# A change to a kernel

A Trainium2 kernel in raw Bass. Each change is traced through the code before it is run; then its result is given, and at the end why.

## The inputs

From the reference program:

~~~python
D_MODEL = 1024
BATCH = 1
SEQ = 512
DEPTH = 1
HEAD_DIM = 64
SB_WIDTH = D_MODEL // 2
N_HEADS_SB = SB_WIDTH // HEAD_DIM
DSA_WIDTH = D_MODEL // 2
N_HEADS_DSA = DSA_WIDTH // HEAD_DIM
KV_DIM = HEAD_DIM
IDX_HEADS = 8
IDX_DIM = 64
INDEX_TOPK_MAX = 256
BLOCK_Q = 128
REL_BUCKETS = 32
REL_MAX_DIST = 128
N_EXPERTS = 16
N_GROUPS = 4
EXPERTS_PER_GROUP = N_EXPERTS // N_GROUPS
TOP_K = 2
D_EXPERT = D_MODEL // 2
N_MOD = 6
EPS = 1e-6
IN_SIZES = [SB_WIDTH, SB_WIDTH, SB_WIDTH,
            DSA_WIDTH, KV_DIM, KV_DIM,
            IDX_HEADS * IDX_DIM, IDX_DIM, IDX_HEADS,
            D_MODEL, D_MODEL]
N_IN = int(sum(IN_SIZES))
IN_OFFSETS = [int(o) for o in np.cumsum(IN_SIZES)[:-1]]
kernel_name = "hybrid_stickbreak_dsa_grouped_moe_adaln"
_drawn_inputs = setup_inputs
def setup_inputs(seed: int = 0) -> dict:
    key = jax.random.key(seed)
    ks = jax.random.split(key, 20)
    f32 = jnp.float32
    nrm = lambda k, shape, s: jax.random.normal(k, shape, f32) * s
    return {
        "x": nrm(ks[0], (BATCH, SEQ, D_MODEL), 1.0),
        "c": nrm(ks[1], (BATCH, D_MODEL), 1.0),
        "w_ada": nrm(ks[2], (DEPTH, D_MODEL, N_MOD * D_MODEL), 0.5 * D_MODEL ** -0.5),
        "b_ada": nrm(ks[3], (DEPTH, N_MOD * D_MODEL), 0.02),
        "norm1_g": 1.0 + nrm(ks[4], (DEPTH, D_MODEL), 0.02),
        "w_in": nrm(ks[5], (DEPTH, D_MODEL, N_IN), D_MODEL ** -0.5),
        "q_norm_g": 1.0 + nrm(ks[6], (DEPTH, HEAD_DIM), 0.02),
        "k_norm_g": 1.0 + nrm(ks[7], (DEPTH, KV_DIM), 0.02),
        "rel_bias": nrm(ks[8], (REL_BUCKETS, N_HEADS_DSA), 0.5),
        "w_o_a": nrm(ks[9], (DEPTH, SB_WIDTH, D_MODEL), SB_WIDTH ** -0.5),
        "w_o_b": nrm(ks[10], (DEPTH, DSA_WIDTH, D_MODEL), DSA_WIDTH ** -0.5),
        "w_out": nrm(ks[11], (DEPTH, D_MODEL, D_MODEL), D_MODEL ** -0.5),
        "norm2_g": 1.0 + nrm(ks[12], (DEPTH, D_MODEL), 0.02),
        "router_w": nrm(ks[13], (D_MODEL, N_EXPERTS), D_MODEL ** -0.5),
        "router_b": nrm(ks[14], (N_EXPERTS,), 0.01),
        "w_gate": nrm(ks[15], (DEPTH, N_EXPERTS, D_MODEL, D_EXPERT), D_MODEL ** -0.5),
        "w_up": nrm(ks[16], (DEPTH, N_EXPERTS, D_MODEL, D_EXPERT), D_MODEL ** -0.5),
        "w_down": nrm(ks[17], (DEPTH, N_EXPERTS, D_EXPERT, D_MODEL), D_EXPERT ** -0.5),
    }
def setup_inputs(seed=0):
    import zlib
    import numpy as np
    out = dict(_drawn_inputs(seed))
    spreads = {}
    factors = {'norm1_g': 5.329,
     'q_norm_g': 8.0,
     'k_norm_g': 8.0,
     'rel_bias': 3.441,
     'norm2_g': 3.106,
     'router_b': 3.045}
    for name, (base, spread) in spreads.items():
        noise = np.random.default_rng([zlib.crc32(name.encode()), seed]).standard_normal(out[name].shape)
        drawn = base * np.exp(spread * noise) if base else spread * noise
        out[name] = __import__('jax').numpy.asarray(drawn.astype(out[name].dtype))
    for name, factor in factors.items():
        out[name] = (out[name] * factor).astype(out[name].dtype)
    return out
~~~

## The kernel

This version passes the check below. Parts that the changes do not touch are left out, as marked.

~~~python
from contextlib import ExitStack
import numpy as np
import concourse.bass as bass
from concourse import mybir
F32 = mybir.dt.float32
F32R = mybir.dt.float32r
BF16 = mybir.dt.bfloat16
I32 = mybir.dt.int32
ALU = mybir.AluOpType
ACT = mybir.ActivationFunctionType
AX = mybir.AxisListType
P = 128
D = 1024
S = 512
KD = D // P
NT = S // P
# ... lines 17 to 20 left out
N_EXP = 16
# ... lines 22 to 45 left out
EC = 6
# ... lines 47 to 56 left out
def hybrid_layer(nc, x, c, w_ada, b_ada, norm1_g, w_in, q_norm_g, k_norm_g, rel_bias, w_o_a, w_o_b,
                 w_out, norm2_g, router_w, router_b, w_gate, w_up, w_down, onehot, out):
    mod_d = nc.dram_tensor("mod_scratch", [2, 1, 2 * D], F32, kind="Internal").ap()
# ... lines 60 to 62 left out
    def at(name, shape, dt, kb):
        assert BASE + kb * 1024 + int(np.prod(shape[1:])) * (2 if dt == BF16 else 4) <= 229368
        return nc.alloc_sbuf_tensor_at(name, [P] + shape, dt, offset=BASE + int(kb * 1024))
# ... lines 66 to 72 left out
    hn = at("hn", [NT, D], F32, 128)
    xres = at("xres", [NT, D], F32, 112)
# ... lines 75 to 117 left out
    r_pr = at("r_pr", [NG, EPG], F32, 173.25)
    r_gs = at("r_gs", [NT, GROUPS], F32, 173.5)
    r_best = at("r_best", [NT, GROUPS], F32, 173.5625)
    r_tot = at("r_tot", [NT], F32, 173.625)
# ... lines 122 to 128 stand in the diff
    silu = at("silu", [F_EXP], F32, 178)
    hidT_hi = at("hidT_hi", [4, P], F32R, 180)
    hidT_lo = at("hidT_lo", [4, P], F32R, 198)
    gate2 = at("gate2", [D], F32, 174)
# ... lines 133 to 136 left out
    small = [202.0]
    def tiny(name, shape, dt=F32):
        kb = small[0]
        n = int(np.prod(shape)) * (2 if dt == BF16 else 4)
        small[0] = kb + (n + 31) // 32 * 32 / 1024
        return at(name, shape, dt, kb)
    ident = tiny("ident", [P])
    ones = tiny("ones", [P])
    slot_t = at("slot_t", [NT, N_EXP, 4], F32R, small[0])
    negones = tiny("negones", [P])
# ... lines 147 to 154 stand in the diff
    neg_gt = tiny("neg_gt", [P], BF16)
    iota = tiny("iota", [P])
    c_col = tiny("c_col", [KD])
    sc_col = tiny("sc_col", [KD])
# ... lines 159 to 165 left out
    st = tiny("st", [NT, 10])
# ... lines 167 to 173 left out
    slot_tok = tiny("slot_tok", [N_EXP], I32)
    with ExitStack() as ctx:
        psum = ctx.enter_context(nc.psum_tensor("ps", [P, 8, 512], F32))
        ps = [psum[:, i, :] for i in range(8)]
        zt = [psum[:, 0:2, :], psum[:, 2:4, :]]
        sd = psum[:, 5:7, :]
        def sem(name):
            return ctx.enter_context(nc.semaphore(name))
# ... lines 182 to 218 left out
        N_EARLY = len(chunks)
# ... lines 220 to 224 left out
        mixed, rest = chunks[:N_EARLY], ada_list
        for ch, n in zip(chunks[N_EARLY:], (0, 0, 4, 4, 3, 5, 0, 0)):
            mixed += rest[:n] + [ch]
            rest = rest[n:]
# ... lines 229 to 235 left out
        for half in range(2):
# ... lines 237 to 239 left out
        for half in range(2):
# ... lines 241 to 261 left out
        raw_in = [sem(f"raw_in{i}") for i in range(RAW + 2)]
        chunk_split = sem("chunk_split")
        hi_ready = sem("hi_ready")
        w_used = sem("w_used")
        ld_x = [sem(f"ld_x_tile{i}") for i in range(NT)]
        ld_c, ld_bg, ld_small, ld_rel = (sem(n) for n in ("ld_c", "ld_bias_gain", "ld_small", "ld_rel"))
        ld_toepA, ld_toepB, ld_x2, ld_g1, ld_r2, ld_g2 = (
            sem(n) for n in ("ld_toepA", "ld_toepB", "ld_x2", "ld_gate1", "ld_rows2", "ld_gate2"))
        ld_bada = {part: sem(f"ld_bada{part}") for part in (1, 2)}
        gate_ps, gate_sb, gate_sig = sem("gates_ps"), sem("gates_sb"), sem("gates_sig")
        st_bias, st_mod, st_out = sem("st_bias"), sem("st_mod"), sem("st_out")
        const_ready = sem("const_ready")
        pool_chain = sem("pool_chain")
        dve_chain = sem("dve_chain")
        act_chain = sem("act_chain")
        sc_ready = sem("sc_ready")
        bias_ps, bias_sb = sem("bias_ps"), sem("bias_sb")
        seg_ready = sem("seg_ready")
        evac = [sem("evac_low"), sem("evac_high")]
        early_ok, bg_ps, bg_sb = sem("early_constants"), sem("bias_gain_ps"), sem("bias_gain_sb")
        h_ss, h_sd, h_rows, xT_ps, xT_sb, hT_hi, hT_sp = (
            sem(n) for n in ("h_ss", "h_sd", "h_rows", "xT_ps", "xT_sb", "hT_hi", "hT_sp"))
        mod1_ps, mod1_sb, h_full = (sem(n) for n in ("mod1_ps", "mod1_sb", "h_full"))
        qk_var, qk_sd, qk_norm = sem("qk_var"), sem("qk_sd"), sem("qk_norm")
        z_ps, z_soft, sp_ready, s_ps, a_ready = (
            sem(n) for n in ("z_ps", "z_soft", "sp_ready", "s_ps", "a_ready"))
        oa_ps, oa_hi, oa_sp = sem("oa_ps"), sem("oa_hi"), sem("oa_sp")
        side_ps, side_sb = sem("side_ps"), sem("side_sb")
        score_ok, score_cut = sem("score_ok"), sem("score_cut")
        mask_ready = sem("mask_ready")
        l_ps, l_sb, p_exp, p_norm, pT_ps, pT_sb = (
            sem(n) for n in ("l_ps", "l_sb", "p_exp", "p_norm", "pT_ps", "pT_sb"))
        ob_ps, ob_hi, ob_sp = sem("ob_ps"), sem("ob_hi"), sem("ob_sp")
        merged_ok, m_hi, m_sp = sem("merged_ok"), sem("m_hi"), sem("m_sp")
        x1_ready, h2_ss, h2_base, h2_sd, h2_rs, h2_rows, st_rows = (
            sem(n) for n in ("x1_ready", "h2_ss", "h2_base", "h2_sd", "h2_rs", "h2_rows", "st_rows"))
# ... lines 298 to 310 stand in the diff
                ("ka", 1, True), ("ada2", 1, None), ("qi", 0, True), ("va", 1, False)]
        for half in range(2):
            SEGS += [(f"oa{half}", 0, True), (f"ob{half}", 1, True)]
        SEGS += [("wo0", 0, False), ("wo1", 1, False)]
        seg_at = {name: n for n, (name, _, _) in enumerate(SEGS)}
        def seg_done(name, m):
            return 4 * seg_at[name] + m + 1
        def half_before(name):
            half = SEGS[seg_at[name]][1]
# ... lines 320 to 351 left out
        def _(sp):
            sp.dma_start(c_col[:, :], c[0].rearrange("(k p) -> p k", p=P),
                         allow_slow_non_contiguous=True).then_inc(ld_c, 16)
            def load(n):
# ... lines 356 to 359 left out
                for a, b, src in pieces:
                    sp.dma_start(cols(raw[r], a, b, nk), src).then_inc(raw_in[r], 16)
# ... lines 362 to 372 left out
            def stage_loads(X, e, b, first_):
                z0 = 0 if first_ else 10 - 6 * b
# ... lines 375 to 413 left out
        def _(pool):
# ... lines 415 to 445 left out
            pool.dma_start(qkg[:, 0:DH], q_norm_g.partition_broadcast(P).rearrange("p a d -> p (a d)")).then_inc(ld_small, 16)
            pool.dma_start(qkg[:, DH:2 * DH], k_norm_g.partition_broadcast(P).rearrange("p a d -> p (a d)")).then_inc(ld_small, 16)
            pool.dma_start(rw[:, :, :], router_w.rearrange("(k p) e -> p k e", p=P)).then_inc(ld_small, 16)
            pool.dma_start(rb[:, :], router_b.partition_broadcast(P)).then_inc(ld_small, 16)
            pool.wait_ge(hT_sp, 4)
            for part in (1, 2):
                link(pool.memset(acc[part % 2][:, :], 0.0))
                pool.dma_start(acc[part % 2][0:1, :], b_ada[:, part * 2 * D:(part + 1) * 2 * D]).then_inc(ld_bada[part], 16)
# ... lines 454 to 459 left out
            pool.dma_start(mod_d[0], modrow[0:1, :]).then_inc(st_mod, 16)
            pool.wait_ge(evac[1], half_before("ada2") + 4)
            pool.dma_start(mod_d[1], modrow[0:1, :]).then_inc(st_mod, 16)
# ... lines 463 to 474 left out
            pool.wait_ge(st_mod, 32)
            pool.dma_start(xres[:, :, :], x[0].rearrange("(t p) d -> p t d", p=P)).then_inc(ld_x2, 16)
            pool.dma_start(gate1[:, :], mod_d[0][:, 0:D].partition_broadcast(P).rearrange("p a d -> p (a d)")).then_inc(ld_g1, 16)
            pool.wait_ge(ob_ps, 2 * NT)
# ... lines 479 to 484 stand in the diff
                pool.dma_start(ov[:, tt], xres[:, tt]).then_inc(st_x1, 16)
                pool.wait_ge(h2_rows, tt + 1)
                pool.dma_start(rows_d.rearrange("(t p) d -> p t d", p=P)[:, tt], hn[:, tt]).then_inc(st_rows, 16)
            pool.wait_ge(r_ps, NT)
            pool.dma_start(gate2[:, :], mod_d[1][:, D:2 * D].partition_broadcast(P).rearrange("p a d -> p (a d)")).then_inc(ld_g2, 16)
            pool.wait_ge(st_x1, 16 * NT)
            def scatter(X):
                pool.wait_ge(y_sb, 2 * X + 2)
                if X:
                    pool.wait_ge(scat, 16 * X)
# ... lines 495 to 506 stand in the diff
                for X in range(X0, X0 + N_EXP, 2):
                    if X > X0:
                        scatter(X - 2)
                    if X + 2 < X0 + N_EXP:
                        fetch(X + 2)
                        fetch(X + 3)
                    if X > X0:
                        scatter(X - 1)
                scatter(X0 + N_EXP - 2)
                scatter(X0 + N_EXP - 1)
# ... lines 517 to 520 left out
            with pool.If(more > 0):
                for p in range(1, PASSES):
                    expert_pass(p * N_EXP)
                pool.wait_ge(scat, 16 * PASSES * N_EXP)
            pool.wait_ge(scat, 16 * N_EXP)
        @block.tensor
        def _(pe):
# ... lines 528 to 536 left out
            def seg(name, X, between=None):
# ... lines 538 to 541 left out
                for ci, n in enumerate(raws):
# ... lines 543 to 545 left out
                    for m in range(4):
                        for k in range(4):
                            kk = 4 * ci + k
# ... lines 549 to 702 left out
            def gates_to(end):
                while n_fill[0] < min(end, 128):
                    t = n_fill[0]
                    n_fill[0] += 1
                    b, kk = t // 8, t % 8
# ... lines 708 to 748 left out
            def turn(p):
# ... lines 750 to 810 left out
            def logit_bias():
# ... lines 812 to 816 left out
            def router(tt, k0=0, k1=KD):
# ... lines 818 to 822 left out
                elif k0 == 0:
                    pe.wait_ge(x1T_act, 4)
                    pe.wait_ge(x1_ready, 5)
# ... lines 826 to 834 left out
            def out_cols(m, ci, k0, k1):
                split_ready(wo1[ci])
                for k in range(k0, k1):
                    kk = 4 * ci + k
                    last = three(bank("wo1", m)[:, :], tuple(x_[:, kk, P * m:P * m + P] for x_ in H),
                                 wpart(w_of[wo1[ci]], k, 0, 512), kk == 0, kk == KD - 1)
                if k1 == 4:
                    if ci:
                        last.then_inc(seg_ready, 1)
# ... lines 844 to 871 left out
                      stop=False, skip_group_check=True)
            for tt in range(NT):
                last = pe.matmul(pos[:, N_EXP * (tt + 1):].rearrange("p (t e) -> p t e", e=N_EXP), ones[:, :],
# ... lines 875 to 904 stand in the diff
                for k in range(4):
                    kk = 4 * (cc % 2) + k
                    m = three(ps[cc // 2][:, :], (hgT_hi[:, b, kk, :], hgT_lo[:, b, kk, :]),
# ... lines 908 to 918 stand in the diff
                        for k in range(2):
                            f = 2 * h + k
                            a = D * k + 512 * n
                            m = three(ps[5 + n][:, :], (hidT_hi[:, f, :], hidT_lo[:, f, :]),
                                      (e_hi[s_][:, a:a + 512], e_lo[s_][:, a:a + 512]), f == 0, f == 3)
                    m.then_inc(e_used, 1)
            def turn_hid(X):
                pe.wait_ge(hid_ok, X + 1)
                for f in range(4):
                    t = pe.transpose(ps[4][:, P * f:P * f + P], silu[:, P * f:P * f + P], ident[:, :])
                t.then_inc(hidT_ps, 1)
            def stage(X, e, b, first_, last_, more_=True):
# ... lines 931 to 960 stand in the diff
                    stage(X0 + q * 2, q * 2, 0, False, False)
# ... lines 962 to 974 stand in the diff
            n_chain = [0]
            def link(ins):
                n_chain[0] += 1
# ... lines 978 to 992 left out
            for tt in range(NT):
                act.wait_ge(ld_x[tt], 16)
                act.activation(junk1[tt % 2][:, :], xres[:, tt, :], ACT.Square, accum_out=st[:, tt, 0:1]).then_inc(h_ss, 1)
                act.wait_ge(h_ss, tt + 1)
                act.activation(st[:, tt, 1:2], st[:, tt, 0:1], ACT.Sqrt, bias=epsc[:, 0:1], scale=1.0 / D).then_inc(h_sd, 1)
            raws = [n for n in range(N_RAW) if n in w_of]
            todo = iter(raws)
            def x_copy(k, src):
                act.activation(xT[:, k, :], ps[src][:, :], ACT.Copy).then_inc(xT_sb, 1)
            def h_high(u):
                act.wait_ge(mod1_sb, u + 1)
                for k in PARTS[u]:
                    src = xT[:, k, :] if k else ps[0][:, :]
                    if k:
                        act.wait_ge(xT_sb, KD - 1)
                    act.activation(hfull[:, k % 4, :], src, ACT.Identity, bias=mod1[:, 0, k:k + 1],
                                   scale=mod1[:, 1, k:k + 1]).then_inc(h_full, 1)
                    act.wait_ge(h_full, k + 1)
                    act.activation(act_hi[:, k, :], hfull[:, k % 4, :], ACT.Copy).then_inc(hT_hi, 1)
# ... lines 1012 to 1025 left out
            def seg_copy(name, dst, scale=1.0):
                half = SEGS[seg_at[name]][1]
# ... lines 1028 to 1129 left out
            def exps(p):
# ... lines 1131 to 1133 left out
                for r in range(2):
                    c_ = 2 * (p % 2) + r
                    act.activation(lrow[p % 2][:, r, 0:w], lrow[p % 2][:, r, 0:w], ACT.Exp, scale=-1.0,
                                   bias=nmax[:, c_:c_ + 1],
# ... lines 1138 to 1149 left out
            def ob_high(n):
                i, g = n // 2, n % 2
                act.wait_ge(ob_ps, n + 1)
                act.activation(obT[0][:, 2 * g:2 * g + 2, P * i:P * i + P],
                               ps[6][:, 0:2 * P].rearrange("p (e s) -> p e s", e=2), ACT.Copy).then_inc(ob_hi, 1)
# ... lines 1155 to 1175 left out
            def merge_high(k):
                act.wait_ge(merged_ok, k + 1)
                act.wait_ge(gate_ps, 16)
                act.activation(act_hi[:, k, :], g_a[:, k, :], ACT.Copy).then_inc(m_hi, 1)
# ... lines 1180 to 1186 left out
            def square(half, tt):
                n = 4 * half + tt
                act.wait_ge(x1_ready, n + 1)
                if n:
                    act.wait_ge(h2_ss, n)
                act.activation(junk[:, :], xres[:, tt, 512 * half:512 * half + 512], ACT.Square,
                               accum_out=st[:, tt, 2 + half:3 + half]).then_inc(h2_ss, 1)
            def deviation(tt):
                act.wait_ge(h2_ss, NT + tt + 1)
                act.wait_ge(h2_base, 1)
                act.activation(st[:, tt, 5:6], st[:, tt, 3:4], ACT.Sqrt, bias=st[:, tt, 4:5], scale=1.0 / D
                               ).then_inc(h2_sd, 1)
            def x1_copy(half, tt):
                n = 4 * half + tt
                act.wait_ge(x1T_ps, n + 1)
                if half and tt >= 2:
# ... lines 1203 to 1211 stand in the diff
                if not isinstance(z, int) or z >= E_SPL:
                    act.wait_ge(e_used, z - E_SPL + 1)
                elif z < 3:
                    act.wait_ge(*used[N_W - 3 + z])
                else:
                    act.wait_ge(h2_rows, NT)
                    act.wait_ge(r_ps, NT)
                    act.wait_ge(st_x1, 16 * NT)
                act.activation(e_hi[s_][:, :], e_raw[r][:, :], ACT.Copy).then_inc(e_top, 1)
# ... lines 1221 to 1223 left out
            high_e(0, 0, 1)
            for tt in range(NT):
                x1_copy(0, tt)
            for tt in range(NT - 1):
# ... lines 1228 to 1256 stand in the diff
                nz, nz0 = EC * X + 4, 4 + 6 * b
                high_e(z + 3, z0 + 3, Y + 1)
                if not first_:
                    high_e(z + 4, z0 + 4, Y + 1)
                act.wait_ge(e_used, z + 2)
                if not isinstance(X, int) or X >= 1:
                    act.wait_ge(hidT_ps, X)
                act.activation(silu[:, :], ps[0][:, :], ACT.Silu).then_inc(silu_ok, 1)
# ... lines 1265 to 1290 stand in the diff
                    stage(X0 + q * 2, Y0 + q, 0, False, False)
                    stage(X0 + q * 2 + 1, Y0 + q, 1, False, False)
                stage(X0 + N_EXP - 2, Y0 + N_EXP // 2 - 1, 0, False, False)
                stage(X0 + N_EXP - 1, Y0 + N_EXP // 2 - 1, 1, False, True)
            expert_pass(0, 0)
# ... lines 1296 to 1302 left out
        def _(dve):
# ... lines 1304 to 1308 left out
            def low(n):
# ... lines 1310 to 1314 left out
                dve.tensor_tensor(lo, r, hi.bitcast(F32), ALU.subtract).then_inc(chunk_split, 1)
            def ada_step(n):
# ... lines 1317 to 1322 left out
                dve.scalar_tensor_tensor(out=a, in0=raw[raw_slot[n]][:, :], scalar=sc_col[:, k:k + 1], in1=a,
                                         op0=ALU.mult, op1=ALU.add).then_inc(chunk_split, 1)
# ... lines 1325 to 1332 left out
            for tt in range(NT):
                dve.wait_ge(h_sd, tt + 1)
                link(dve.reciprocal(st[:, tt, 1:2], st[:, tt, 1:2]))
                dve.tensor_scalar(xres[:, tt, :], xres[:, tt, :], st[:, tt, 1:2], None, ALU.mult).then_inc(h_rows, 1)
# ... lines 1337 to 1530 left out
            def gated(name):
                half, k = int(name[2]), {"a": 0, "b": 1}[name[1]]
                dve.wait_ge(gate_sig, 2 * half + k + 1)
                for m in range(4):
                    j = 4 * half + m
                    dve.wait_ge(seg_ready, seg_done(name, m))
                    t = (g_a, g_b)[k][:, j, :]
                    dve.tensor_tensor(t, bank(name, m)[:, :], t, ALU.mult).then_inc(evac[k], 1)
                    if k:
                        dve.wait_ge(evac[1], half_before(name) + m + 1)
                        dve.tensor_tensor(g_a[:, j, :], g_a[:, j, :], t, ALU.add).then_inc(merged_ok, 1)
# ... lines 1542 to 1556 left out
            def residual(half, m):
                name = f"wo{half}"
                dve.wait_ge(seg_ready, seg_done(name, m))
                t = etmp[m % 2][:, :]
                a = slice(512 * half, 512 * half + 512)
                dve.tensor_tensor(t, bank(name, m)[:, :], gate1[:, a], ALU.mult).then_inc(evac[half], 1)
                dve.wait_ge(evac[half], half_before(name) + m + 1)
                dve.tensor_tensor(xres[:, m, a], xres[:, m, a], t, ALU.add).then_inc(x1_ready, 1)
            def prepare():
                dve.wait_ge(ld_r2, 48)
                link(dve.scalar_tensor_tensor(out=amp2c[:, :], in0=sc2c[:, :], scalar=1.0, in1=g2c[:, :], op0=ALU.add,
                                              op1=ALU.mult))
# ... lines 1569 to 1576 stand in the diff
            def logit(tt):
                dve.wait_ge(r_ps, tt + 1)
                dve.wait_ge(h2_rs, tt + 1)
                src = ps[4][:, 0:N_EXP] if tt == 3 else ps[3][:, N_EXP * tt:N_EXP * tt + N_EXP]
                link(dve.scalar_tensor_tensor(out=comb[:, tt, :], in0=src, scalar=st[:, tt, 5:6], in1=lbias[:, :],
                                              op0=ALU.mult, op1=ALU.add))
                dve.tensor_reduce(nmax[:, tt:tt + 1], comb[:, tt, :], AX.X, ALU.max, negate=True).then_inc(r_lg, 1)
# ... lines 1584 to 1592 left out
            dve.tensor_scalar(st[:, :, 4:5], st[:, :, 2:3], 1.0 / D, EPS, ALU.mult, ALU.add).then_inc(h2_base, 1)
            def low_e(z, zi):
                r, s_ = zi % E_RAW, zi % E_SPL
# ... lines 1596 to 1620 stand in the diff
                mine = v.unsqueeze(3).broadcast_to([P, n, EPG, EPG])
                other = v.unsqueeze(2).broadcast_to([P, n, EPG, EPG])
                dve.tensor_tensor(r_gt[:, 0:n], other, mine, ALU.is_gt)
# ... lines 1624 to 1627 left out
                link(dve.tensor_reduce(dst, r_gt[:, 0:n], AX.X, ALU.add))
# ... lines 1629 to 1636 left out
            dve.tensor_tensor(pr, r_top[:, :, :], bestb, ALU.mult).then_inc(r_sel, 1)
# ... lines 1638 to 1643 left out
            dve.tensor_tensor(slot_t[:, :, :, 2], wts, slot_t[:, :, :, 1].bitcast(F32), ALU.subtract).then_inc(tab_ok, 1)
# ... lines 1645 to 1649 left out
            link(dve.tensor_tensor(posm[:, :, :], posm[:, :, :], counts[:, :].unsqueeze(1).broadcast_to([P, NT, N_EXP]),
                                   ALU.add))
            rank = r_gt[:, :, :, :].rearrange("p a b c -> p (a b c)")[:, 0:NT * N_EXP].rearrange("p (t e) -> p t e", t=NT)
            link(dve.tensor_tensor(rank, ps[5][:, 0:NT * N_EXP].rearrange("p (t e) -> p t e", t=NT), posm[:, :, :],
                                   ALU.subtract))
            link(dve.tensor_tensor(rank, rank, comb[:, :, :], ALU.mult))
            link(dve.tensor_tensor(posm[:, :, :], posm[:, :, :], rank, ALU.add))
# ... lines 1657 to 1675 stand in the diff
                    dve.wait_ge(scat, 16 * X)
                for n in range(2):
# ... lines 1678 to 1692 stand in the diff
                nz, nz0 = EC * X + 4, 4 + 6 * b
                if not first_ and not second_:
                    scaled(X - 2, e - 2, b)
                low_e(z + 3, z0 + 3)
                if b == 0 and more_:
                    pick(X + 2, e + 2)
                if not first_:
                    low_e(z + 4, z0 + 4)
                    low_e(z + 5, z0 + 5)
                low_e(nz, nz0)
                dve.wait_ge(silu_ok, X + 1)
                dve.wait_ge(e_used, z + 4)
# ... lines 1705 to 1752 stand in the diff
                    dve.wait_ge(hg_ps, p * (2 * N_EXP))
# ... lines 1754 to 1760 stand in the diff
def kernel(**inputs):
    import concourse.bacc as bacc
    from concourse.bass_utils import run_bass_kernel_spmd
# ... lines 1764 to 1771 left out
~~~

## The check

Each version is built for the chip and then run in the instruction-level simulator with its race detector on. The run must end, and the outputs must be finite and agree with the reference within bounds. A version can fail by a data race, a semaphore race, a deadlock, NaN or inf, wrong values, a read of memory that it has not written, or a refusal by the build. The simulator fills memory that was never written with NaN and refuses most reads of bytes that still belong to an earlier tile. The race detector takes semaphore waits and drains, with what follows from them, as order. Queue order serves between TensorE's matmuls and transposes, except in the row-tile case below; on another engine it does not order a compute instruction's write after an earlier compute instruction's read, whatever the distance. It also counts as data races, when nothing orders them, two engines on one PSUM bank and 32-partition quadrant, reads included; two matmuls from different row tiles of one tiling mode into one bank and quadrant; and two Pool instructions in which different Q7 cores both read or both write the same 16 partitions, the cores being counted from each operand's start partition. A wait on an engine's compute instruction covers its earlier compute instructions. Most reads of SBUF or PSUM bytes last written under another tensor's name are refused, padding included.

## Change 1, to the kernel above

~~~diff
--- before.py
+++ after.py
@@ -122,7 +122,9 @@
     lbias = at("lbias", [N_EXP], F32, 173.65625)
     hgT_hi = at("hgT_hi", [2, KD, P], F32R, 144)
     hgT_lo = at("hgT_lo", [2, KD, P], F32R, 152)
-    hm = at("hm", [2, KD, P], F32, 152)
+    amp2r = at("amp2r", [D], F32, 160)
+    shift2r = at("shift2r", [D], F32, 164)
+    g2r = at("g2r", [D], F32, 148)
     ys = at("ys", [D], F32, 160)
     gx = [at(f"gx{i}", [D], F32, 164 + 4 * i) for i in range(2)]
     sel = [at(f"sel{i}", [NT, P], F32R, (200, 172)[i]) for i in range(2)]
@@ -147,8 +149,8 @@
     negtri = tiny("negtri", [P])
     posm = at("posm", [NT, N_EXP], F32, small[0])
     before = tiny("before", [P])
-    sc2c, sh2c, g2c, amp2c, nsh2c = (at(n, [KD], F32, small[0] + i / 32)
-                                     for i, n in enumerate(("sc2c", "sh2c", "g2c", "amp2c", "nsh2c")))
+    sc2c, sh2c, g2c, amp2c = (at(n, [KD], F32, small[0] + i / 32)
+                                     for i, n in enumerate(("sc2c", "sh2c", "g2c", "amp2c")))
     identb = tiny("identb", [P], BF16)
     slot_w = at("slot_w", [N_EXP], F32, small[0])
     neg_ge = tiny("neg_ge", [P], BF16)
@@ -298,13 +300,16 @@
         x1T_ps, x1T_act, x1T_dve, r_ps, r_exp, r_sel, pos_ps, route_ok = (
             sem(n) for n in ("x1T_ps", "x1T_by_act", "x1T_by_dve", "router_ps", "router_exp", "route_sel", "pos_ps",
                              "route_ok"))
-        prep_ok, lb_ps, lb_ok, hg_hm = sem("router_prep"), sem("logit_bias_ps"), sem("logit_bias"), sem("hg_less_shift")
+        prep_ok, lb_ps, lb_ok = sem("router_prep"), sem("logit_bias_ps"), sem("logit_bias")
+        ld_rw2, amp_ok, rows_amp = sem("ld_rows2_wide"), sem("amp2_row"), sem("rows_by_amp")
+        hidT_h2, hidT_sp2 = sem("hidT_hi_rest"), sem("hidT_split_rest")
         r_lg = sem("router_logits")
         sel_ready, hg_ps, hg_hi, hg_sp, g_ps, u_ps, silu_ok, hid_ok, hidT_ps, hidT_h, hidT_sp = (
             sem(n) for n in ("sel_ready", "hg_ps", "hg_hi", "hg_split", "gate_ps", "up_ps", "silu_ok", "hid_ok",
                              "hidT_ps", "hidT_hi", "hidT_split"))
         st_x1, idx_ok, y_sb, scat = sem("st_x1"), sem("slot_index"), sem("y_scaled"), sem("scattered")
-        tab_ok, ws_ps, posm_ok, rows_in = sem("slot_table"), sem("slot_ps"), sem("posm_ok"), sem("rows_in")
+        tab_ok, ws_ps, posm_ok = sem("slot_table"), sem("slot_ps"), sem("posm_ok")
+        rows_in = [sem("rows_in_even"), sem("rows_in_odd")]
         e_in = [sem(f"expert_in{i}") for i in range(E_RAW)]
         e_top, e_split, e_used = sem("expert_hi"), sem("expert_split"), sem("expert_used")
         SEGS = [("misc", 1, None), ("qb", 0, False), ("qa", 1, True), ("ada1", 0, None),
@@ -479,6 +484,10 @@
             for dst, src in ((sc2c, mod_d[1][0, 0:D]), (sh2c, mod_d[0][0, D:2 * D]), (g2c, norm2_g[0])):
                 pool.dma_start(dst[:, :], src.rearrange("(k p) -> p k", p=P), allow_slow_non_contiguous=True
                                ).then_inc(ld_r2, 16)
+            for dst, src in ((amp2r, mod_d[1][:, 0:D]), (shift2r, mod_d[0][:, D:2 * D])):
+                pool.dma_start(dst[:, :], src.partition_broadcast(P).rearrange("p a d -> p (a d)")).then_inc(ld_rw2, 16)
+            pool.wait_ge(seg_ready, seg_done("ob1", 3))
+            pool.dma_start(g2r[:, :], norm2_g.partition_broadcast(P).rearrange("p a d -> p (a d)")).then_inc(ld_rw2, 16)
             ov = out[0].rearrange("(t p) d -> p t d", p=P)
             for tt in range(NT):
                 pool.wait_ge(x1_ready, NT + tt + 1)
@@ -495,12 +504,12 @@
                 pool.indirect_dma_start(out[0], bass.IndirectOffsetOnAxis(slot_tok[:, X % N_EXP:X % N_EXP + 1], 0),
                                         ys[:, :], None, compute_op=ALU.add).then_inc(scat, 16)
             def fetch(X):
-                pool.wait_ge(idx_ok, X - X % 2 + 2)
+                pool.wait_ge(idx_ok, X + 1)
                 if X >= 2:
-                    pool.wait_ge(hg_ps, 2 * (X - X % 2))
+                    pool.wait_ge(hg_ps, 2 * X - 2)
                 pool.indirect_dma_start(gx[X % 2][:, :], None, rows_d,
                                         bass.IndirectOffsetOnAxis(slot_tok[:, X % N_EXP:X % N_EXP + 1], 0)
-                                        ).then_inc(rows_in, 16)
+                                        ).then_inc(rows_in[X % 2], 16)
             def expert_pass(X0):
                 fetch(X0)
                 fetch(X0 + 1)
@@ -875,30 +884,33 @@
                                  comb[:, tt:tt + 1, :].broadcast_to([P, NT - tt, N_EXP]), start=False,
                                  stop=(tt == NT - 1), skip_group_check=True)
             last.then_inc(pos_ps, 1)
-            def turn_rows(X, units):
-                for u in units:
-                    if u == 0:
-                        pe.wait_ge(rows_in, 16 * X + 32)
-                    if not isinstance(X, int) or X > 0 or u >= 2:
-                        pe.wait_ge(hg_sp, 2 * X + u - 1)
-                    for j in range(2):
-                        kk = 2 * u + j
-                        for b in range(2):
-                            last = pe.transpose(ps[2 + u % 2][:, P * (2 * j + b):P * (2 * j + b) + P],
-                                                gx[b][:, P * kk:P * kk + P], ident[:, :])
+            def turn_rows(X, b):
+                pe.wait_ge(rows_in[b], 8 * X + 16 - 8 * b)
+                if not isinstance(X, int) or X > 0:
+                    pe.wait_ge(hg_sp, 2 * X)
+                for u in range(2):
+                    for j in range(4):
+                        kk = 4 * u + j
+                        last = pe.transpose(ps[2 + u][:, P * j:P * j + P], gx[b][:, P * kk:P * kk + P], ident[:, :])
                     last.then_inc(hg_ps, 1)
-            def slot_table(X, e):
-                pe.wait_ge(sel_ready, X + 2)
+            def slot_table(X, e, singly=False):
+                pe.wait_ge(sel_ready, X + (1 if singly else 2))
                 if not isinstance(X, int) or X > 0:
                     pe.wait_ge(idx_ok, X)
                 else:
                     pe.wait_ge(tab_ok, 1)
                 for b in range(2):
+                    if singly and b:
+                        pe.wait_ge(sel_ready, X + 2)
+                        pe.wait_ge(idx_ok, X + 1)
                     for tt in range(NT):
                         last = pe.matmul(ps[7][:, 4 * b:4 * b + 4], sel[b][:, tt, :],
                                          slot_t[:, tt, bass.ds(e + b, 1), :].rearrange("p a n -> p (a n)"),
                                          start=(tt == 0), stop=(tt == NT - 1))
-                last.then_inc(ws_ps, 2)
+                    if singly:
+                        last.then_inc(ws_ps, 1)
+                if not singly:
+                    last.then_inc(ws_ps, 2)
             def up_chunk(X, cc, b, z0, z):
                 pe.wait_ge(e_split, z + 1)
                 s_ = (z0 + cc) % E_SPL
@@ -908,11 +920,14 @@
                               (e_hi[s_][:, 512 * k:512 * k + 512], e_lo[s_][:, 512 * k:512 * k + 512]),
                               kk == 0, kk == KD - 1)
                 m.then_inc(e_used, 1)
-            def down(X, z0, z):
-                pe.wait_ge(hidT_sp, X + 1)
-                if not isinstance(X, int) or X > 0:
-                    pe.wait_ge(y_sb, 2 * X)
-                for h in range(2):
+            def down(X, z0, z, halves=(0, 1), rest=None):
+                if 0 in halves:
+                    pe.wait_ge(hidT_sp, X + 1)
+                    if not isinstance(X, int) or X > 0:
+                        pe.wait_ge(y_sb, 2 * X)
+                for h in halves:
+                    if h and rest is not None:
+                        pe.wait_ge(hidT_sp2, rest)
                     pe.wait_ge(e_split, z + h + 1)
                     s_ = (z0 + h) % E_SPL
                     for n in range(2):
@@ -931,30 +946,30 @@
                 z0 = 0 if first_ else 10 - 6 * b
                 z = EC * X - (0 if first_ else 2)
                 fresh = isinstance(X, int) and X == 0
-                if b == 0:
-                    pe.wait_ge(hg_sp, 2 * X + 2)
+                pe.wait_ge(hg_sp, 2 * X + 1)
                 if not fresh:
                     pe.wait_ge(silu_ok, X)
                 up_chunk(X, 0, b, z0, z)
-                if b == 0:
-                    pe.wait_ge(hg_sp, 2 * X + 4)
+                pe.wait_ge(hg_sp, 2 * X + 2)
                 up_chunk(X, 1, b, z0, z + 1)
                 if not fresh:
                     pe.wait_ge(hid_ok, X)
                 up_chunk(X, 2, b, z0, z + 2)
                 up_chunk(X, 3, b, z0, z + 3)
-                if b == 1 and not last_:
-                    turn_rows(X + 1, (0, 1))
+                if last_:
+                    down(X - 1, z0 + 4, z + 4, (0,))
+                    turn_hid(X)
+                    down(X - 1, z0 + 4, z + 4, (1,))
+                    return
+                turn_rows(X + 1, 1 - b)
                 if not first_:
                     down(X - 1, z0 + 4, z + 4)
-                if b == 1 and not last_:
-                    turn_rows(X + 1, (2, 3))
                 turn_hid(X)
                 if b == 0 and more_:
                     slot_table(X + 2, e + 2)
-            def expert_pass(X0):
-                slot_table(X0, 0)
-                turn_rows(X0, range(4))
+            def expert_pass(X0, turn):
+                slot_table(X0, 0, True)
+                turn_rows(X0, 0)
                 stage(X0, 0, 0, True, False)
                 stage(X0 + 1, 1, 1, False, False)
                 with pe.Fori(1, N_EXP // 2 - 1) as q:
@@ -962,13 +977,13 @@
                     stage(X0 + q * 2 + 1, q * 2 + 1, 1, False, False)
                 stage(X0 + N_EXP - 2, N_EXP - 2, 0, False, False, False)
                 stage(X0 + N_EXP - 1, N_EXP - 1, 1, False, True)
-                down(X0 + N_EXP - 1, 10, EC * (X0 + N_EXP) - 2)
-            expert_pass(0)
+                down(X0 + N_EXP - 1, 10, EC * (X0 + N_EXP) - 2, (0, 1), turn)
+            expert_pass(0, 1)
             pe.wait_ge(route_ok, 1)
             more = pe.value_load(over[0:1, 0:1], min_val=0, max_val=1)
             with pe.If(more > 0):
                 with pe.Fori(1, PASSES) as p:
-                    expert_pass(p * N_EXP)
+                    expert_pass(p * N_EXP, p + 1)
                 pe.nop()
         @block.scalar
         def _(act):
@@ -1203,9 +1218,6 @@
                     act.wait_ge(r_ps, tt - 1)
                 dst = x1T_b[tt % 2][:, :, :] if half else x1T_a[:, tt, :, :]
                 act.activation(dst, ps[n % 3][:, :].rearrange("p (k s) -> p k s", k=4), ACT.Copy).then_inc(x1T_act, 1)
-            def rows_scaled(tt):
-                act.wait_ge(h2_rs, tt + 1)
-                act.activation(hn[:, tt, :], xres[:, tt, :], ACT.Copy, scale=st[:, tt, 5:6]).then_inc(h2_rows, 1)
             def high_e(z, zi, turn):
                 r, s_ = zi % E_RAW, zi % E_SPL
                 act.wait_ge(e_in[r], 16 * turn)
@@ -1228,29 +1240,19 @@
                 square(1, tt)
                 deviation(tt)
                 x1_copy(1, tt)
-                rows_scaled(tt)
             square(1, NT - 1)
             deviation(NT - 1)
             act.preload_act_table_set("natural_log_exp_and_others")
             for tt in range(NT):
                 act.wait_ge(r_lg, tt + 1)
                 act.activation(comb[:, tt, :], comb[:, tt, :], ACT.Exp, bias=nmax[:, tt:tt + 1]).then_inc(r_exp, 1)
-            rows_scaled(NT - 1)
             high_e(1, 1, 1)
             high_e(2, 2, 1)
-            def hg_high(X, u):
-                act.wait_ge(hg_ps, 2 * X + u + 1)
-                for j in range(2):
-                    kk = 2 * u + j
-                    last = act.activation(hgT_hi[:, :, kk, :], ps[2 + u % 2][:, 2 * P * j:2 * P * j + 2 * P].rearrange(
-                        "p (b s) -> p b s", b=2), ACT.Identity, bias=sh2c[:, kk:kk + 1], scale=amp2c[:, kk:kk + 1])
-                last.then_inc(hg_hi, 1)
-                act.wait_ge(hg_hi, 2 * X + u + 1)
-                for j in range(2):
-                    kk = 2 * u + j
-                    last = act.activation(hm[:, :, kk, :], hgT_hi[:, :, kk, :].bitcast(F32), ACT.Identity,
-                                          bias=nsh2c[:, kk:kk + 1])
-                last.then_inc(hg_hm, 1)
+            def hg_high(X, b):
+                for u in range(2):
+                    act.wait_ge(hg_ps, 2 * X + u + 1)
+                    act.activation(hgT_hi[:, b, 4 * u:4 * u + 4, :], ps[2 + u][:, :].rearrange("p (k s) -> p k s", k=4),
+                                   ACT.Copy).then_inc(hg_hi, 1)
             def stage(X, Y, b, first_, last_):
                 z = EC * X - (0 if first_ else 2)
                 z0 = 0 if first_ else 10 - 6 * b
@@ -1265,26 +1267,25 @@
                 if not first_:
                     high_e(z + 5, z0 + 5, Y + 1)
                 high_e(nz, nz0, Y + 1)
-                turn = b == 1 and not last_
-                if turn:
-                    hg_high(X + 1, 0)
-                    hg_high(X + 1, 1)
+                if not last_:
+                    hg_high(X + 1, 1 - b)
                 high_e(nz + 1, nz0 + 1, Y + 1)
-                if turn:
-                    high_e(nz + 2, nz0 + 2, Y + 2)
-                    hg_high(X + 1, 2)
-                    hg_high(X + 1, 3)
                 act.wait_ge(hidT_ps, X + 1)
+                if last_:
+                    act.activation(hidT_hi[:, 0:2, :], ps[4][:, 0:2 * P].rearrange("p (k s) -> p k s", k=2), ACT.Copy
+                                   ).then_inc(hidT_h, 1)
+                    act.wait_ge(e_used, nz + 0)
+                    act.activation(hidT_hi[:, 2:4, :], ps[4][:, 2 * P:4 * P].rearrange("p (k s) -> p k s", k=2), ACT.Copy
+                                   ).then_inc(hidT_h2, 1)
+                    return
                 act.activation(hidT_hi[:, :, :], ps[4][:, :].rearrange("p (k s) -> p k s", k=4), ACT.Copy
                                ).then_inc(hidT_h, 1)
-                if not last_ and not turn:
-                    high_e(nz + 2, nz0 + 2, Y + 1)
+                high_e(nz + 2, nz0 + 2, Y + 1 + b)
             def expert_pass(X0, Y0):
                 if not isinstance(X0, int):
                     for cc in range(3):
                         high_e(EC * X0 + cc, cc, Y0 + 1)
-                for u in range(4):
-                    hg_high(X0, u)
+                hg_high(X0, 0)
                 stage(X0, Y0, 0, True, False)
                 stage(X0 + 1, Y0, 1, False, False)
                 with act.Fori(1, N_EXP // 2 - 1) as q:
@@ -1569,8 +1570,22 @@
                 dve.tensor_tensor(rwm[:, :, :], rw[:, :, :], amp2c[:, :].unsqueeze(2).broadcast_to([P, KD, N_EXP]), ALU.mult)
                 link(dve.memset(slot_t[:, :, :, :].bitcast(F32), 0.0))
                 dve.tensor_copy(slot_t[:, :, :, 0], tid[:, :].unsqueeze(2).broadcast_to([P, NT, N_EXP]))
-                dve.tensor_scalar(nsh2c[:, :], sh2c[:, :], -1.0, None, ALU.mult)
                 dve.tensor_copy(shb[:, :, :], sh2c[:, :].unsqueeze(2).broadcast_to([P, KD, P])).then_inc(prep_ok, 1)
+            def amp_row():
+                dve.wait_ge(ld_rw2, 48)
+                dve.scalar_tensor_tensor(out=amp2r[:, :], in0=amp2r[:, :], scalar=1.0, in1=g2r[:, :], op0=ALU.add,
+                                         op1=ALU.mult).then_inc(amp_ok, 1)
+                dve.wait_ge(amp_ok, 1)
+            def by_amp(half, t0, t1):
+                a = slice(512 * half, 512 * half + 512)
+                dve.wait_ge(x1_ready, 4 * half + t1)
+                dve.tensor_tensor(hn[:, t0:t1, a], xres[:, t0:t1, a],
+                                  amp2r[:, a].unsqueeze(1).broadcast_to([P, t1 - t0, 512]), ALU.mult).then_inc(rows_amp, 1)
+            def modulated(tt):
+                dve.wait_ge(rows_amp, 2 + tt)
+                dve.wait_ge(h2_rs, tt + 1)
+                dve.scalar_tensor_tensor(out=hn[:, tt, :], in0=hn[:, tt, :], scalar=st[:, tt, 5:6], in1=shift2r[:, :],
+                                         op0=ALU.mult, op1=ALU.add).then_inc(h2_rows, 1)
             def rstd(tt):
                 dve.wait_ge(h2_sd, tt + 1)
                 dve.reciprocal(st[:, tt, 5:6], st[:, tt, 5:6]).then_inc(h2_rs, 1)
@@ -1596,25 +1611,35 @@
                 dve.wait_ge(e_top, z + 1)
                 dve.tensor_tensor(e_lo[s_][:, :], e_raw[r][:, :], e_hi[s_][:, :].bitcast(F32), ALU.subtract
                                   ).then_inc(e_split, 1)
+            amp_row()
+            by_amp(0, 0, NT)
             dve.wait_ge(lb_ps, 1)
             dve.tensor_tensor(lbias[:, :], ps[3][:, 64:64 + N_EXP], rb[:, :], ALU.add).then_inc(lb_ok, 1)
             dve.wait_ge(lb_ok, 1)
             low_e(0, 0)
             residual(1, 0)
+            by_amp(1, 0, 1)
             rstd(0)
             residual(1, 1)
+            by_amp(1, 1, 2)
+            modulated(0)
             logit(0)
             rstd(1)
             residual(1, 2)
+            by_amp(1, 2, 3)
+            modulated(1)
             logit(1)
             rstd(2)
             residual(1, 3)
+            by_amp(1, 3, 4)
             logit(2)
             dve.wait_ge(x1T_ps, 2 * NT)
             dve.wait_ge(r_ps, 2)
             dve.tensor_copy(x1T_b[1][:, :, :], ps[1][:, :].rearrange("p (k s) -> p k s", k=4)).then_inc(x1T_dve, 1)
             rstd(3)
+            modulated(2)
             logit(3)
+            modulated(3)
             dve.wait_ge(r_exp, NT)
             pr = comb[:, :, :].rearrange("p t (g e) -> p (t g) e", g=GROUPS)
             def ranks(dst, v, n):
@@ -1657,19 +1682,17 @@
             dve.tensor_scalar(over[:, :], over_f[:, :], P + 0.5, None, ALU.is_gt).then_inc(route_ok, 1)
             def pick(X, e):
                 if not isinstance(X, int) or X >= 2:
-                    dve.wait_ge(hg_ps, 2 * X)
                     dve.wait_ge(ws_ps, X)
                 for b in range(2):
                     dve.tensor_tensor(sel[b][:, :, :], iota[:, :].unsqueeze(1).broadcast_to([P, NT, P]),
                                       posm[:, :, bass.ds(e + b, 1)].broadcast_to([P, NT, P]), ALU.is_equal
                                       ).then_inc(sel_ready, 1)
-            def slot_index(X, e, again):
-                dve.wait_ge(ws_ps, X + 2)
+            def slot_index(X, e, again, b):
+                dve.wait_ge(ws_ps, X + b + 1)
                 if again:
-                    dve.wait_ge(scat, 16 * (X - N_EXP + 2))
-                found = ps[7][:, 0:8].rearrange("p (b n) -> p b n", n=4)
-                dve.tensor_copy(slot_tok[:, bass.ds(e, 2)].unsqueeze(2), found[:, :, 0:1])
-                dve.tensor_reduce(slot_w[:, bass.ds(e, 2)], found[:, :, 1:3], AX.X, ALU.add).then_inc(idx_ok, 2)
+                    dve.wait_ge(scat, 16 * (X - N_EXP + 1 + b))
+                dve.tensor_copy(slot_tok[:, bass.ds(e + b, 1)], ps[7][:, 4 * b:4 * b + 1])
+                dve.tensor_reduce(slot_w[:, bass.ds(e + b, 1)], ps[7][:, 4 * b + 1:4 * b + 3], AX.X, ALU.add).then_inc(idx_ok, 1)
             def scaled(X, e, b, last_=False):
                 dve.wait_ge(e_used, EC * X + (6 if last_ else 10))
                 if not isinstance(X, int) or X >= 1:
@@ -1678,15 +1701,11 @@
                     dve.scalar_tensor_tensor(out=ys[:, 512 * n:512 * n + 512], in0=ps[5 + n][:, :],
                                              scalar=slot_w[:, bass.ds(e, 1)], in1=gate2[:, 512 * n:512 * n + 512],
                                              op0=ALU.mult, op1=ALU.mult).then_inc(y_sb, 1)
-            def hg_low(X, u):
-                dve.wait_ge(hg_hm, 2 * X + u + 1)
-                for j in range(2):
-                    kk = 2 * u + j
-                    last = dve.scalar_tensor_tensor(
-                        out=hgT_lo[:, :, kk, :], in0=ps[2 + u % 2][:, 2 * P * j:2 * P * j + 2 * P].rearrange(
-                            "p (b s) -> p b s", b=2), scalar=amp2c[:, kk:kk + 1], in1=hm[:, :, kk, :], op0=ALU.mult,
-                        op1=ALU.subtract)
-                last.then_inc(hg_sp, 1)
+            def hg_low(X, b):
+                for u in range(2):
+                    dve.wait_ge(hg_hi, 2 * X + u + 1)
+                    dve.tensor_tensor(hgT_lo[:, b, 4 * u:4 * u + 4, :], ps[2 + u][:, :].rearrange("p (k s) -> p k s", k=4),
+                                      hgT_hi[:, b, 4 * u:4 * u + 4, :].bitcast(F32), ALU.subtract).then_inc(hg_sp, 1)
             def stage(X, e, b, first_, second_, last_, again, more_=True):
                 z = EC * X - (0 if first_ else 2)
                 z0 = 0 if first_ else 10 - 6 * b
@@ -1705,48 +1724,50 @@
                 if not isinstance(X, int) or X >= 1:
                     dve.wait_ge(hidT_ps, X)
                 dve.tensor_tensor(silu[:, :], ps[1][:, :], silu[:, :], ALU.mult).then_inc(hid_ok, 1)
-                turn = b == 1 and not last_
-                if turn:
-                    hg_low(X + 1, 0)
-                    hg_low(X + 1, 1)
+                if last_ is None:
+                    hg_low(X + 1, 1 - b)
                 low_e(nz + 1, nz0 + 1)
-                if turn:
-                    low_e(nz + 2, nz0 + 2)
-                    hg_low(X + 1, 2)
-                    hg_low(X + 1, 3)
+                if last_ is not None:
+                    dve.wait_ge(hidT_h, X + 1)
+                    dve.tensor_tensor(hidT_lo[:, 0:2, :], ps[4][:, 0:2 * P].rearrange("p (k s) -> p k s", k=2),
+                                      hidT_hi[:, 0:2, :].bitcast(F32), ALU.subtract).then_inc(hidT_sp, 1)
+                    dve.wait_ge(hidT_h2, last_)
+                    dve.tensor_tensor(hidT_lo[:, 2:4, :], ps[4][:, 2 * P:4 * P].rearrange("p (k s) -> p k s", k=2),
+                                      hidT_hi[:, 2:4, :].bitcast(F32), ALU.subtract).then_inc(hidT_sp2, 1)
+                    return
                 dve.wait_ge(hidT_h, X + 1)
                 dve.tensor_tensor(hidT_lo[:, :, :], ps[4][:, :].rearrange("p (k s) -> p k s", k=4),
                                   hidT_hi[:, :, :].bitcast(F32), ALU.subtract).then_inc(hidT_sp, 1)
                 if b == 0 and more_:
-                    slot_index(X + 2, e + 2, again)
-                if not last_ and not turn:
-                    low_e(nz + 2, nz0 + 2)
-            def expert_pass(X0):
+                    for j in range(2):
+                        slot_index(X + 2, e + 2, again, j)
+                low_e(nz + 2, nz0 + 2)
+            def expert_pass(X0, turn):
                 again = not isinstance(X0, int)
                 pick(X0, 0)
-                slot_index(X0, 0, again)
+                for j in range(2):
+                    slot_index(X0, 0, again, j)
                 if again:
                     for cc in range(3):
                         low_e(EC * X0 + cc, cc)
                 else:
                     low_e(1, 1)
-                for u in range(4):
-                    hg_low(X0, u)
+                hg_low(X0, 0)
                 if not again:
                     low_e(2, 2)
                     dve.wait_ge(ld_g2, 16)
-                stage(X0, 0, 0, True, False, False, again)
-                stage(X0 + 1, 1, 1, False, True, False, again)
-                stage(X0 + 2, 2, 0, False, False, False, again)
-                stage(X0 + 3, 3, 1, False, False, False, again)
+                stage(X0, 0, 0, True, False, None, again)
+                stage(X0 + 1, 1, 1, False, True, None, again)
+                stage(X0 + 2, 2, 0, False, False, None, again)
+                stage(X0 + 3, 3, 1, False, False, None, again)
                 with dve.Fori(2, N_EXP // 2 - 1) as q:
-                    stage(X0 + q * 2, q * 2, 0, False, False, False, again)
-                    stage(X0 + q * 2 + 1, q * 2 + 1, 1, False, False, False, again)
-                stage(X0 + N_EXP - 2, N_EXP - 2, 0, False, False, False, again, False)
-                stage(X0 + N_EXP - 1, N_EXP - 1, 1, False, False, True, again)
+                    stage(X0 + q * 2, q * 2, 0, False, False, None, again)
+                    stage(X0 + q * 2 + 1, q * 2 + 1, 1, False, False, None, again)
+                stage(X0 + N_EXP - 2, N_EXP - 2, 0, False, False, None, again, False)
+                stage(X0 + N_EXP - 1, N_EXP - 1, 1, False, False, turn, again)
                 scaled(X0 + N_EXP - 2, N_EXP - 2, 0)
                 scaled(X0 + N_EXP - 1, N_EXP - 1, 1, True)
-            expert_pass(0)
+            expert_pass(0, 1)
             more = dve.value_load(over[0:1, 0:1], min_val=0, max_val=1)
             with dve.If(more > 0):
                 with dve.Fori(1, PASSES) as p:
@@ -1754,7 +1775,7 @@
                     dve.wait_ge(ws_ps, p * N_EXP)
                     dve.tensor_scalar(posm[:, :, :], posm[:, :, :], float(-P), None, ALU.add).then_inc(posm_ok, 1)
                     dve.wait_ge(posm_ok, p)
-                    expert_pass(p * N_EXP)
+                    expert_pass(p * N_EXP, p + 1)
                 dve.nop()
 _INS = ["x", "c", "w_ada", "b_ada", "norm1_g", "w_in", "q_norm_g", "k_norm_g", "rel_bias", "w_o_a", "w_o_b", "w_out",
         "norm2_g", "router_w", "router_b", "w_gate", "w_up", "w_down"]
~~~

### Trace

1. Hunks in order.
 - Layout: `hm` is removed. `amp2r` takes KB 160-164, `shift2r` 164-168, `g2r` 148-152.
 - `nsh2c` goes.
 - Semaphores: `hg_hm` is out. `ld_rw2`, `amp_ok`, `rows_amp`, `hidT_h2`, `hidT_sp2` come in, and `rows_in` becomes a pair.
 - Pool: three wide loads. `fetch` waits on single experts.
 - PE: `turn_rows(X, b)` works per expert on banks 2 and 3. `slot_table` may go singly. `down` takes halves, and the last stage is split around `turn_hid`.
 - ACT: `rows_scaled` is removed, `hg_high` becomes a plain copy, the last `hidT_hi` copy comes in two pieces.
 - DVE: `amp_row`, `by_amp`, `modulated`, a per-expert `slot_index`, `hg_low` without the affine, and a last `hidT_lo` in two pieces.

2. Wide rows. `amp_row` waits `ld_rw2` 48, which is three loads of 16. It writes `amp2r` and waits `amp_ok`. `g2r` is loaded after `ob1` ends on PE, and PE does not need DVE's `amp_row` for that, so no cycle appears. The earlier owners of KB 148-152 and 160-168 are in lines left out.

3. Row counts. `by_amp(0, 0, NT)` brings `rows_amp` to 1, and the four half-1 calls bring it to 2, 3, 4, 5. `modulated(tt)` waits 2, 3, 4, 5. Each half-1 call waits `x1_ready` at 5, 6, 7, 8, matching `residual(1, m)`. The `st` scale is covered by `h2_rs`. The last `modulated(3)` follows `logit(3)` and precedes the wait on `r_exp`, so the router does not wait in a circle.

4. Do the new rows live long enough? `gx[0]` overwrites `shift2r` at 164. `fetch(0)` waits `idx_ok` 1, incremented on DVE after `modulated(3)`, so that closes. `hgT_hi[:, 1]` overwrites `g2r` later in the same chain. `ys` overwrites `amp2r` only after `e_used`, which follows PE's use of fetched rows.

5. Fetch and turn. `rows_in[b]` is awaited at 8X+16-8b: X=0 gives 16, X=1 gives 16, X=2 gives 32, X=3 gives 32, X=14 gives 128, X=15 gives 128. That is 16 per fetch of that parity. Reuse of `gx[X % 2]` needs `hg_ps` 2X-2: for X=2 it is 2 (expert 0 turned), for X=5 it is 8 (expert 3 turned in stage 2). The pool sequence scatter(0), fetch(4), fetch(5), scatter(1) needs only DVE stage 2 and PE stage 2 before fetch(5), so stage 3 gets its rows.

6. Banks 2 and 3. PE waits `hg_sp` 2X before overwriting. DVE reads bank 2 after `hg_hi` 2X+1 while ACT may read bank 3, which is a different bank. DVE reads bank 3 after 2X+2. Stage X waits `hg_sp` 2X+1 for kk 0-3 and 2X+2 for kk 4-7. Half 1-b of `hgT_hi` is rewritten only after `hg_ps` of a turn queued behind the older expert's matmuls.

7. Single slot tables. Does PE write columns 4:8 of bank 7 while DVE reads 0:4? In the single form PE waits `idx_ok` X+1 before b=1, and DVE increments it on the reduce after its copy, which closes the question. In the loop form one increment of 2 releases both `slot_index` calls after all matmuls. The reduce of `[P, 2]` to `[P, 1]` fits. `pick` loses its `hg_ps` wait but keeps `ws_ps` X, which covers PE's reads of both `sel` buffers.

8. Last stage, X=15 of pass 0: z = 88, nz = 94. PE issues `down(14, ..., (0,))`, then `turn_hid(15)`, which writes bank 4, then `down(14, ..., (1,))`. `e_used` is 92 after the up chunks, 93 after half 0, 94 after half 1. ACT's `wait_ge(e_used, nz + 0)` is 94, so `hidT_hi[:, 2:4]` is not overwritten under expert 14's second half. The SBUF side is sound. `down(15)` waits `hidT_sp` 16 for half 0 and `hidT_sp2` 1 for half 1, which is sound too.

9. Bank 4 in that stage. ACT reads `ps[4][:, 0:2 * P]` and increments `hidT_h`. DVE waits `hidT_h` 16 and reads `ps[4][:, 0:2 * P]`. ACT meanwhile waits `e_used` 94 and reads `ps[4][:, 2 * P:4 * P]`. Both are in one 2 KiB bank and cover all four quadrants. Is ACT's second read ordered against DVE's first?
 - DVE before ACT would need `e_used` 94 to imply DVE's read. The half-1 `down` waits `e_split` 92+1+1 = 94, given by `low_e(93)`. DVE runs that in this stage before the `silu` product, ahead of its bank 4 read. `rest` is None there, so no `hidT_sp2` wait applies, and half 0 waits only `hidT_sp` 15 and `y_sb` 28. None of these follows DVE's read.
 - ACT before DVE would need `hidT_h` 16 to cover the second copy. It is incremented by the first. `hidT_h2` is awaited only after DVE's first read.
 So neither direction is ordered. The Trainium skill's PSUM page says ScalarE and VectorE reads of one bank and quadrant collide even at disjoint columns, and that reads against reads are included. The check counts it too.

10. Could timing hide it? Half 1 of `down` takes many 512-column matmuls, so DVE's read would usually finish first. The detector goes by waits and drains, and elapsed time is not among those. The earlier full-width form had a single ACT read before `hidT_h` and DVE's read after it, so the pair was ordered there.

11. Remaining places. The last-stage `high_e` and `low_e` end at 95, the final chunk of 96. `high_e(nz + 2, ..., Y + 1 + b)` reproduces both old turn numbers. Later passes count alike: 96 for `e_used`, 32 for `hg_ps`, `turn` p+1 for the rest semaphores.

12. Weighing: counts, slots and arithmetic hold where printed. The unordered pair of step 9 sits in pass 0 and is met on every run as ordering goes. It is the one fault found, a PSUM bank conflict between ACT and DVE on bank 4. The forecast is a data race report, with a remaining chance that only accesses overlapping in time are reported.

Verdict before the run: it fails with a data race (chance of passing: 17 in 100).

### Result

The version failed with a data race.

~~~text
PsumBankConflict: PSUM bank conflict (core 0): Activation READ(ps) and the earlier DVE READ(ps) both use PSUM bank 4, partitions 0-31, and nothing orders them: the earlier instruction is DVE instruction #741 and engine Activation is only synchronized with DVE instructions through #739.
Prior Instruction I-7822 : DVE TensorTensor wait:S[hidT_hi]>=16 out=[dt.float32r@hidT_lo_144_set:[[512, 128], [1, 256]]] in=[dt.float32@ps_set+2048:[[4096, 128], [1, 256]], dt.float32@hidT_hi_143_set:[[512, 128], [1, 256]]] op=AluOpType.subtract  update:S[hidT_split]++1
Current Instruction I-6157 : ACT Activation wait:S[expert_used]>=94 out=[dt.float32r@hidT_hi_143_set+256:[[512, 128], [1, 256]]] in=[dt.float32@ps_set+2304:[[4096, 128], [1, 256]], 0, 1, 0] func=ActivationFunctionType.Copy  update:S[hidT_hi_rest]++1
~~~

## Trying a fix

Step 9 found it. I-7822 is DVE's bank 4 read into `hidT_lo[:, 0:2]`, instruction #741, and I-6157 is ACT's second copy, which waits only for `e_used` 94 and is ordered through #739. ACT must also wait for `hidT_sp` X + 1, here 16.

~~~diff
--- before.py
+++ after.py
@@ -1276,4 +1276,5 @@
                                    ).then_inc(hidT_h, 1)
                     act.wait_ge(e_used, nz + 0)
+                    act.wait_ge(hidT_sp, X + 1)
                     act.activation(hidT_hi[:, 2:4, :], ps[4][:, 2 * P:4 * P].rearrange("p (k s) -> p k s", k=2), ACT.Copy
                                    ).then_inc(hidT_h2, 1)
~~~

I-7822 itself raises `hidT_sp` to 16, so ACT's second read follows it, and `hidT_h2` already orders DVE's second read after ACT's. No cycle arises: DVE's first read needs only the first copy and work ahead of it. `hidT_sp` rises once per stage, so X + 1 holds in later passes. Banks 2, 3 and 7 show no such pair. A fault hidden past this point, in the pass tail, is the main remaining risk. Chance of passing: 88 in 100.

The patched version passed the check.

The run confirms that waiting for `hidT_sp` X + 1 before the second copy clears the report, and that nothing behind it, the pass tail included, stops the check; the patched version was not run on a chip. The patch cures the fault. It gives up the overlap of ACT's second copy with DVE's first bank 4 read, which the bank rule forbids; the split around `turn_hid` stays. No other printed place needs the same mend.

## Why change 1 failed

The deciding rule is in the check's text and in the Trainium skill's PSUM page: two engines must not access one bank and quadrant at the same time, reads included. The page adds that disjoint columns do not help, and the check reports the pair wherever nothing orders it.

In the kernel before the change, one full-width ACT read preceded `hidT_h`, and DVE read the bank only after that.

A chip has the hazard too: the page reports a collision error and wrong data when such reads overlap. Half 1's matmuls may make overlap less likely but do not exclude it (not run).

The trace in hindsight. Step 9 decided it. Its list of waits behind `e_used` 94 leaves out `hid_ok` 16 in `turn_hid` and `e_split` 93 in half 0, but neither follows DVE's bank 4 read, so its conclusion stands. The message confirms the pair, and that nothing orders ACT's second read after DVE's first. Step 2 rested on left-out lines for the earlier owners of KB 148-152 and 160-168. Step 10's "would usually finish first" is a guess about timing; the result settles that the detector reports the pair all the same. Step 12's doubt, that perhaps only overlapping accesses are reported, is settled too: the message rests on missing order. The patched version adds only one wait and passes, so no other fault in this change stops the check.

To carry over. When one PSUM evacuation is split into pieces read by ScalarE and VectorE in turn, check that every read by one engine is ordered, one way or the other, against every read by the other in the same bank and quadrant; disjoint columns of one bank do not separate them, and a semaphore from TensorE covers, of another engine's work, only what TensorE had waited for and what follows from those waits.
